# A change to a kernel

A Trainium2 kernel in raw Bass for eight cores. Each change is traced through the code before it is run; then its result is given, and at the end why.

## The inputs

From the reference program:

~~~python
D_MODEL = 2048
BATCH = 2
SEQ = 4096
DEPTH = 1
N_HEADS_MOBA = 8
HEAD_DIM_MOBA = 128
MOBA_BLOCK = 256
MOBA_TOPK = 3
MOBA_Q_CHUNK = 32
N_HEADS_RET = 8
HEAD_DIM_RET_QK = 128
HEAD_DIM_RET_V = 256
RET_CHUNK = 128
ROPE_BASE = 10000.0
N_GROUPS = 4
EXPERTS_PER_GROUP = 8
N_EXPERTS = N_GROUPS * EXPERTS_PER_GROUP
EXPERT_TOPK = 2
D_EXPERT = 512
RMS_EPS = 1e-6
GN_EPS = 1e-6
NEG_BIG = -1e30
W_MOBA = N_HEADS_MOBA * HEAD_DIM_MOBA
W_RET_QK = N_HEADS_RET * HEAD_DIM_RET_QK
W_RET_V = N_HEADS_RET * HEAD_DIM_RET_V
IN_SIZES = (W_MOBA, W_MOBA, W_MOBA, W_RET_QK, W_RET_QK, W_RET_V, W_RET_V, D_MODEL, D_MODEL)
N_IN = sum(IN_SIZES)
kernel_name = "hybrid_moba_retention_hmoe_block"
def setup_inputs(seed: int = 0) -> dict:
    key = jax.random.key(seed)
    ks = jax.random.split(key, 16)
    f = jnp.float32
    n = jax.random.normal
    return {
        "x": n(ks[0], (BATCH, SEQ, D_MODEL), f),
        "norm_mix_w": 1.0 + 0.05 * n(ks[1], (DEPTH, D_MODEL), f),
        "w_in": n(ks[2], (DEPTH, D_MODEL, N_IN), f) * D_MODEL ** -0.5,
        "ret_gn_w": 1.0 + 0.05 * n(ks[3], (DEPTH, W_RET_V), f),
        "w_branch_moba": n(ks[4], (DEPTH, W_MOBA, D_MODEL), f) * W_MOBA ** -0.5,
        "w_branch_ret": n(ks[5], (DEPTH, W_RET_V, D_MODEL), f) * W_RET_V ** -0.5,
        "w_out": n(ks[6], (DEPTH, D_MODEL, D_MODEL), f) * D_MODEL ** -0.5,
        "norm_ffn_w": 1.0 + 0.05 * n(ks[7], (DEPTH, D_MODEL), f),
        "w_router_group": n(ks[8], (DEPTH, D_MODEL, N_GROUPS), f) * D_MODEL ** -0.5,
        "b_router_group": 0.01 * n(ks[9], (DEPTH, N_GROUPS), f),
        "w_router_expert": n(ks[10], (DEPTH, N_GROUPS, D_MODEL, EXPERTS_PER_GROUP), f) * D_MODEL ** -0.5,
        "b_router_expert": 0.01 * n(ks[11], (DEPTH, N_GROUPS, EXPERTS_PER_GROUP), f),
        "w_expert_gate": n(ks[12], (DEPTH, N_EXPERTS, D_MODEL, D_EXPERT), f) * D_MODEL ** -0.5,
        "w_expert_up": n(ks[13], (DEPTH, N_EXPERTS, D_MODEL, D_EXPERT), f) * D_MODEL ** -0.5,
        "w_expert_down": n(ks[14], (DEPTH, N_EXPERTS, D_EXPERT, D_MODEL), f) * D_EXPERT ** -0.5,
        "norm_final_w": 1.0 + 0.05 * n(ks[15], (D_MODEL,), f),
    }
~~~

## The kernel

This version passes the check below. Parts that the changes do not touch are left out, as marked.

~~~python
from contextlib import ExitStack
import numpy as np
import ml_dtypes
import concourse.bass as bass
import concourse.mybir as mybir
from concourse.bass_utils import run_bass_kernel_spmd
F32 = mybir.dt.float32
BF16 = mybir.dt.bfloat16
I32 = mybir.dt.int32
AF = mybir.ActivationFunctionType
ALU = mybir.AluOpType
D = 2048
NSLOT = 4096
NOWN = 1024
OWN0 = NSLOT - NOWN
NH = 8
NEXP = 32
DEXP = 512
SCALE = 128.0 ** -0.5
# ... lines 20 to 30 stand in the diff
    pass
CUT = [0]
class Buf:
    __slots__ = ("name", "w", "r", "excl")
    def __init__(self, name, excl=False):
        self.name = name
        self.w = None
        self.r = {}
        self.excl = excl
class Sched:
# ... lines 41 to 46 left out
        self.cnt = {e: 0 for e in self.ENG}
        self.waited = {}
        self.dsem = {}
        self.dcnt = {}
        self.ninst = 0
    def _wait(self, x, tok):
        if tok is None:
            return
        if tok[0] == "dma":
            _, slot, val = tok
            key = (x, "dma", slot)
            if self.waited.get(key, 0) >= val:
                return
            self.eng[x].wait_ge(self.dsem[slot], val)
            self.waited[key] = val
        else:
            e, val = tok
            if e == x and x == "pe":
                return
            key = (x, e)
            if self.waited.get(key, 0) >= val:
                return
            self.eng[x].wait_ge(self.sem[e], val)
            self.waited[key] = val
    def _deps(self, x, reads, writes):
        for b in reads:
            self._wait(x, b.w)
            if b.excl:
                for t in b.r.values():
                    if t[0] != x:
                        self._wait(x, t)
        for b in writes:
            self._wait(x, b.w)
            for t in b.r.values():
                self._wait(x, t)
# ... lines 82 to 89 left out
    def op(self, x, fn, reads=(), writes=()):
        self._deps(x, reads, writes)
        ins = fn(self.eng[x])
        self.cnt[x] += 1
        ins.then_inc(self.sem[x], 1)
        tok = (x, self.cnt[x])
        self._commit(tok, reads, writes)
        self.ninst += 1
        return tok
    def dma(self, q, slot, out, in_, reads=(), writes=()):
        if slot not in self.dsem:
            self.dsem[slot] = self.nc.alloc_semaphore("d_" + slot)
            self.dcnt[slot] = 0
        self._deps(q, reads, writes)
        ins = self.eng[q].dma_start(out=out, in_=in_)
        self.dcnt[slot] += 16
        ins.then_inc(self.dsem[slot], 16)
        tok = ("dma", slot, self.dcnt[slot])
        self._commit(tok, reads, writes)
        self.ninst += 1
        return tok
    def barrier(self):
        for x in self.ENG:
            for e in self.ENG:
                if e != x and self.cnt[e] > 0:
                    self._wait(x, (e, self.cnt[e]))
            for slot, v in self.dcnt.items():
                self._wait(x, ("dma", slot, v))
def build(upto="full", debug=False, nheads=NH):
    nc = bass.Bass("TRN2", target_bir_lowering=False)
    S = Sched(nc)
    DECL.clear()
    early = upto in ("p0", "p1")
    def din(name, shape, dt=F32):
        DECL.append(name)
        return nc.dram_tensor(name, list(shape), dt, kind="ExternalInput")
# ... lines 126 to 138 left out
    if not early:
# ... lines 140 to 142 left out
        wr36_d = din("wr36", [D, 36]).ap()
        br36_d = din("br36", [1, 36])
        weg = din("weg", [NEXP, D, DEXP]).ap()
        weu = din("weu", [NEXP, D, DEXP]).ap()
        wed = din("wed", [NEXP, DEXP, D]).ap()
        nw2_d = din("nw2", [1, D])
        cst_d = din("cst", [128, NCST]).ap()
        cstb_d = din("cstb", [128, 256], BF16).ap()
        out = nc.dram_tensor("out", [NOWN, D], F32, kind="ExternalOutput").ap()
    hT_scr = nc.dram_tensor("hT_scr", [D, NSLOT], BF16).ap()
    oy_scr = nc.dram_tensor("oy_scr", [3072, NOWN], BF16).ap()
    hT_v = hT_scr.rearrange("(c p) s -> p c s", p=128)
# ... lines 155 to 177 stand in the diff
            S.barrier()
# ... lines 179 to 182 left out
    def dbg_out(name, shape, dt=F32):
# ... lines 184 to 186 left out
    pb = [nc.alloc_psum_tensor(f"pb{i}", [128, 512], F32) for i in range(8)]
    b_pb = [Buf(f"pb{i}", excl=True) for i in range(8)]
    def pbf(i):
        return pb[i][:, :].bitcast(BF16)
    def sb(name, shape, dt=F32):
        return nc.alloc_sbuf_tensor("s_" + name, list(shape), dt)
    ident = sb("ident", [128, 128], BF16); b_ident = Buf("ident")
# ... lines 194 to 199 left out
    def rms_tile(src_ap, b_src, junk, b_junk, st, b_st, j):
        S.op("act", lambda e: e.activation(out=junk[:, :], in_=src_ap, func=AF.Square,
                                           accum_out=st[:, 2 * j:2 * j + 1]),
             reads=[b_src], writes=[b_junk, b_st])
        S.op("act", lambda e: e.activation(out=st[:, 2 * j:2 * j + 1], in_=st[:, 2 * j:2 * j + 1],
                                           func=AF.Sqrt, scale=1.0 / D, bias=RMS_EPS),
             reads=[b_st], writes=[b_st])
        S.op("dve", lambda e: e.reciprocal(out=st[:, 2 * j + 1:2 * j + 2], in_=st[:, 2 * j:2 * j + 1]),
             reads=[b_st], writes=[b_st])
    tp_cnt = [0]
    def transpose_tile(hb, b_hb, dst_fn, b_dst_fn, banks=(0, 1, 2, 3, 4, 5, 6, 7)):
# ... lines 211 to 224 left out
    def tmp01(name, shape, dt=F32):
        UNIQ[0] += 1
        return es01.enter_context(nc.sbuf_tensor(f"t{UNIQ[0]}_" + name, list(shape), dt))
# ... lines 228 to 241 left out
    with ExitStack() as es:
        def tmp(name, shape, dt=F32):
            UNIQ[0] += 1
            return es.enter_context(nc.sbuf_tensor(f"t{UNIQ[0]}_" + name, list(shape), dt))
        xst = [tmp(f"xst{i}", [128, D]) for i in range(3)]; b_xst = [Buf(f"xst{i}") for i in range(3)]
        junk = tmp("junk0", [128, D], BF16); b_junk = Buf("junk")
        hb = [tmp(f"hb{i}", [128, D], BF16) for i in range(2)]; b_hb = [Buf(f"hb{i}") for i in range(2)]
        hTg = [tmp(f"hTg{i}", [128, 16, 512], BF16) for i in range(2)]
        b_hTgp = [[Buf(f"hTg{i}_{j}") for j in range(16)] for i in range(2)]
        st = tmp("st0", [128, 8]); b_st = [Buf(f"st{i}") for i in range(4)]
# ... lines 252 to 286 left out
    try:
      with ExitStack() as es:
        def tmp(name, shape, dt=F32):
            UNIQ[0] += 1
            return es.enter_context(nc.sbuf_tensor(f"t{UNIQ[0]}_" + name, list(shape), dt))
# ... lines 292 to 411 left out
        for h in range(nheads):
# ... lines 413 to 415 left out
            for g in range(8):
                own = g >= 6
# ... lines 418 to 425 stand in the diff
                os_ = slice((g - 6) * 512, (g - 5) * 512)
# ... lines 427 to 431 left out
                S.op("dve", lambda e: e.tensor_reduce(out=kms[:, 2 * g:2 * g + 2],
                                                      in_=pb[bk][:, :].rearrange("p (a b) -> p a b", b=256),
                                                      axis=mybir.AxisListType.X, op=ALU.add),
# ... lines 435 to 547 left out
            stc = [0]
# ... lines 549 to 555 stand in the diff
                                      pv=[(128 * a_, obanks[a_], False) for a_ in range(4)]))
                for qb in range(2):
                    i = 2 * P + qb
                    oa_, ob_ = obanks[2 * qb], obanks[2 * qb + 1]
# ... lines 560 to 641 left out
    b_xres = [Buf(f"xres{t}") for t in range(8)]
    sig_f = AF.Sigmoid
    if True:
        mixT = bufA; b_mixT = [Buf(f"mixT{i}") for i in range(2)]
        with ExitStack() as es:
            def tmp(name, shape, dt=F32):
                UNIQ[0] += 1
                return es.enter_context(nc.sbuf_tensor(f"t{UNIQ[0]}_" + name, list(shape), dt))
# ... lines 650 to 681 left out
            for fc in range(16):
# ... lines 683 to 690 stand in the diff
                    base = 4 * st_
# ... lines 692 to 718 left out
        x_scr = nc.dram_tensor("x_scr", [NOWN, D], F32).ap()
        h2_scr = nc.dram_tensor("h2_scr", [NOWN, D], BF16).ap()
        y_scr = nc.dram_tensor("y_scr", [2 * NOWN, D], F32).ap()
        b_xsc = [Buf(f"xsc{t}") for t in range(8)]
# ... lines 723 to 733 stand in the diff
        for e_ in range(NEXP):
            steps.append(("m", e_))
# ... lines 736 to 739 left out
        SORD = list(range(2, NWE)) + [0, 1] + list(range(NWE, NWB))
        SLOT = [SORD[i % NWB] for i in range(3 * len(steps))]
        def load_at(j, k):
            si, m = divmod(j, 3)
            kind, v = steps[si]
# ... lines 745 to 763 stand in the diff
            def load_wo(cg):
                k = cg % 2
# ... lines 766 to 774 left out
            for cg in range(4):
# ... lines 776 to 782 stand in the diff
                for t in range(8):
# ... lines 784 to 789 left out
                    S.op("dve", lambda e: e.tensor_tensor(out=xres[:, t, cg * 512:(cg + 1) * 512], in0=pb[bk][:, :],
# ... lines 791 to 800 stand in the diff
            BCR[bound] = nc.gpsimd.alloc_register(f"bc{bound}")
            nc.gpsimd.reg_mov(BCR[bound], bound)
        return BCR[bound]
    def idma(slot, reads, writes, bound, **kw):
        if slot not in S.dsem:
            S.dsem[slot] = nc.alloc_semaphore("d_" + slot)
            S.dcnt[slot] = 0
        S._deps("pool", reads, writes)
        if S.dcnt[slot]:
            S._wait("pool", ("dma", slot, S.dcnt[slot]))
        ins = nc.gpsimd.indirect_dma_start(bounds_check=bc_reg(bound), oob_is_err=False, **kw)
        S.dcnt[slot] += 16
# ... lines 813 to 842 stand in the diff
        h2T = [tmp(f"h2T{i}", [128, 16, 128], BF16) for i in range(2)]; b_h2T = [[Buf(f"h2T{i}_{j}") for j in range(4)] for i in range(2)]
        Ls = tmp("Ls", [128, 8, 36]); b_L = Buf("L")
        def n2_a(t):
# ... lines 846 to 857 stand in the diff
            hk = t % 2
            transpose_tile(hb[hk], b_hb[hk], lambda cq: h2T[hk][:, 4 * cq:4 * cq + 4, :],
# ... lines 860 to 868 left out
        for t in range(8):
# ... lines 870 to 875 stand in the diff
        Mb = tmp("Mb", [128, 8, 32], BF16); b_Mb = Buf("Mb")
        T32 = tmp("T32", [128, 8, 32]); b_T32 = Buf("T32")
# ... lines 878 to 883 stand in the diff
        def bl(ap, n):
            return ap.unsqueeze(2).to_broadcast([128, 8, n])
# ... lines 886 to 890 left out
        eidx = cst[:, 12:44]
        ones32 = cst[:, 44:76]
        iblk = cst[:, 76:76 + NB]
# ... lines 894 to 900 stand in the diff
        def v_(fn, eng="dve", extra=()):
            S.op(eng, fn, reads=rl + list(extra), writes=[b_R, b_sm])
# ... lines 903 to 946 left out
        tot = T32[:, 0, :]
        mov = T32[:, 1, :]
        inc = T32[:, 2, :]
# ... lines 950 to 957 stand in the diff
        vop(lambda e: e.tensor_tensor(out=OVT[:, :, :], in0=inc.unsqueeze(1).to_broadcast([128, NOV, 32]),
# ... lines 959 to 971 stand in the diff
                             (o_ + 2, bov.unsqueeze(1).to_broadcast([128, 8, 32]))):
                vop(lambda e: e.tensor_tensor(out=NE[:, :, :], in0=Mk[k][:, :, :], in1=src, op=ALU.mult), [b_Mk[k], b_POS, b_T32, b_cst], [b_NE])
                vop(lambda e: e.tensor_reduce(out=sm[:, dst, :], in_=NE[:, :, :], axis=AX, op=ALU.add), [b_NE], [b_sm])
            p_, e0, bo, jj, t_ = (sm[:, o_ + i, :] for i in range(5))
            rs_ = [b_sm]
            vop(lambda e: e.tensor_scalar(out=jj, in0=p_, scalar1=128.0, scalar2=None, op0=ALU.is_ge), rs_, [b_sm])
# ... lines 978 to 986 stand in the diff
        whi = tmp("whi", [128, 2, 8], BF16); wmid = tmp("wmid", [128, 2, 8], BF16); wf = tmp("wf", [128, 4, 16]); b_wf = Buf("wf")
# ... lines 988 to 991 left out
        vop(lambda e: e.tensor_tensor(out=wf[:, 3, :], in0=wsrc, in1=wf[:, 0, :], op=ALU.subtract), [b_sm, b_wf], [b_wf])
# ... lines 993 to 1019 stand in the diff
        rll = [b_LL, b_F1]
        fa, fb = F1[:, 0:NB], F1[:, NB:2 * NB]
        vop(lambda e: e.tensor_scalar(out=fa, in0=LL[:, NB:2 * NB], scalar1=0.0, scalar2=1048576.0, op0=ALU.is_equal, op1=ALU.mult), rll, [b_F1])
# ... lines 1023 to 1027 left out
        vop(lambda e: e.tensor_copy(out=oidx_t[:, :], in_=fa), [b_F1], [b_idx])
        vop(lambda e: e.tensor_copy(out=idx_t[:, :], in_=fb), [b_F1], [b_idx])
# ... lines 1030 to 1109 stand in the diff
                         reads=[b_pb[bk], b_wcol], writes=[b_ysb[i]])
# ... lines 1111 to 1121 stand in the diff
            UNIQ[0] += 1
            return es.enter_context(nc.sbuf_tensor(f"t{UNIQ[0]}_" + name, list(shape), dt))
# ... lines 1124 to 1155 stand in the diff
    f32 = np.float32
# ... lines 1157 to 1159 left out
    kk = np.arange(128)[:, None]; qq = np.arange(128)[None, :]
# ... lines 1161 to 1170 left out
    half = 64
# ... lines 1172 to 1194 left out
    cst = np.zeros((128, NCST), f32)
    cst[:, 0:4] = [4, 3, 2, 1]
# ... lines 1197 to 1207 stand in the diff
def make_in_maps(x, norm_mix_w, w_in, ret_gn_w, w_branch_moba, w_branch_ret, w_out, norm_ffn_w,
# ... lines 1209 to 1254 left out
~~~

## The check

Each version is built for the chip and then run in the instruction-level simulator with its race detector on. The run must end, and the outputs must be finite and agree with the reference within bounds. A version can fail by a data race, a semaphore race, a deadlock, NaN or inf, wrong values, a read of memory that it has not written, or a refusal by the build. The simulator fills memory that was never written with NaN and refuses most reads of bytes that still belong to an earlier tile.

## Change 1, to the kernel above

~~~diff
--- before.py
+++ after.py
@@ -20,11 +20,11 @@
 NEG = -30000.0
 RMS_EPS = 1e-6
 GN_EPS = 1e-6
-NOV = 15
+NOV = 12
 NWB = 9
 NWE = 5
-NPRE = 0
-NCST = 76 + 47 + 15 + 1 + 128 + 4
+NBLK = 2 * NEXP + NOV
+NCST = 76 + NBLK + NOV + 1 + 128 + 12
 DECL = []
 UNIQ = [0]
 class _Cut(Exception):
@@ -155,23 +155,8 @@
     b_scr = [Buf(f"scr{g}") for g in range(8)]
     b_oy = Buf("oy")
     if not early:
-        pcw = [nc.dram_tensor(f"pcw{m}", [NEXP * 512, 2048], BF16).ap() for m in range(3)]
-        PCW = [w_.rearrange("(e p q) n -> e p (q n)", p=128, q=4) for w_ in pcw]
-        MATS = (weg.rearrange("e (p c) n -> e p (c n)", p=128), weu.rearrange("e (p c) n -> e p (c n)", p=128),
-                wed.rearrange("e (p f) n -> e p (f n)", p=128))
-    b_pc = [Buf(f"pc{i}") for i in range(3 * NEXP)]
-    pcn = [0]
-    def precast(n):
-        for _ in range(n):
-            i = pcn[0]
-            if i >= NPRE:
-                return
-            pcn[0] += 1
-            e_, m = divmod(i, 3)
-            slot = f"pc{i % 8}"
-            if slot in S.dcnt:
-                S._wait("pool", ("dma", slot, S.dcnt[slot]))
-            S.dma("pool", slot, PCW[m][e_], MATS[m][e_], writes=[b_pc[i]])
+        MATS = (weg.rearrange("e (g p t) n -> e p g (t n)", p=128, t=2), weu.rearrange("e (g p t) n -> e p g (t n)", p=128, t=2),
+                wed.rearrange("e (q p) n -> e p q n", p=128))
     dbg = {}
     def cut(k):
         if CUT[0] == k:
@@ -418,8 +403,6 @@
                 gi = g % 2
                 if not (h > 0 and g < 2):
                     load_grp(g)
-                if g % 2 == 1 or g == 2:
-                    precast(1)
                 if h > 0 and g in (1, 2, 3):
                     (retA, retB, retC)[g - 1](h - 1)
                 gs_ = slice(g * 512, (g + 1) * 512)
@@ -549,7 +532,6 @@
             obanks = (2, 3, 6, 7)
             qkc = [0]
             for P in range(2):
-                precast(2 - P)
                 items = []
                 for kt in range(24):
                     items.append(dict(kt=kt, q0=512 * P, w=512, mask=("sel", kt // 2),
@@ -683,8 +665,6 @@
                 k = fc % 2
                 if fc + 1 < 16:
                     load_fc(fc + 1)
-                if fc % 4:
-                    precast(1)
                 for th in range(2):
                     ts_ = slice(th * 512, (th + 1) * 512)
                     st_ = (2 * fc + th) % 2
@@ -723,11 +703,12 @@
         b_h2 = [Buf(f"h2_{t}") for t in range(8)]
         Wbf = [bufA[:, 8 * i:8 * i + 8, :].rearrange("p a b -> p (a b)") for i in range(2)]
         Wbf += [nc.alloc_sbuf_tensor(f"s_Wbf{i}", [128, 8192], BF16)[:, :] for i in range(2, NWE)]
-        NB = NEXP + NOV
+        NB = NBLK
         b_Wbf = [Buf(f"Wbf{i}") for i in range(NWB)]
-        b_ovq = [[Buf(f"ovq{i}_{q}") for q in range(4)] for i in range(NWB)]
+        b_ovq = [[Buf(f"ovq{i}_{q}") for q in range(8)] for i in range(NWB)]
         idx_t = nc.alloc_sbuf_tensor("s_gidx", [128, NB], I32); oidx_t = nc.alloc_sbuf_tensor("s_oidx", [128, NB], I32)
-        wcol = nc.alloc_sbuf_tensor("s_wcol", [128, NB], F32); ovr = nc.alloc_sbuf_tensor("s_ovr", [128, 4 * NOV], I32)
+        wcol = nc.alloc_sbuf_tensor("s_wcol", [128, NB], F32); ovr8 = nc.alloc_sbuf_tensor("s_ovr8", [128, 8 * NOV], I32)
+        ovr4 = nc.alloc_sbuf_tensor("s_ovr4", [128, 4 * NOV], I32)
         b_idx = Buf("idx"); b_wcol = Buf("wcol"); b_ovr = Buf("ovr")
         steps = []
         ovn = 0
@@ -745,19 +726,35 @@
             if kind == "o":
                 load_ov(v, m, k)
                 return
-            i = 3 * v + m
-            if i < NPRE:
-                S.dma("sp", f"wl{k}", Wbf[k], PCW[m][v], reads=[b_pc[i]], writes=[b_Wbf[k]])
-            else:
-                S.dma("pool", f"wg{k}", Wbf[k], MATS[m][v], writes=[b_Wbf[k]])
-        es_x = ExitStack()
-        xres = es_x.enter_context(nc.sbuf_tensor("t_xres", [128, 8, D], F32))
+            parts = 4 if m == 2 else 8
+            S.dma("pool", f"wg{k}", Wbf[k].rearrange("p (g x) -> p g x", g=parts), MATS[m][v], writes=[b_Wbf[k]] + alias[k])
+        alias = {k: [] for k in range(NWB)}
+        xres = nc.alloc_sbuf_tensor("s_xres", [128, 8, D], F32)
+        for i in range(4):
+            Wbf.append(xres[:, 2 * i:2 * i + 2, :].rearrange("p a b -> p (a b)").bitcast(BF16))
+            alias[NWE + i] = [b_xres[2 * i], b_xres[2 * i + 1]]
+        es_c = ExitStack()
+        def ctmp(name, shape, dt=F32):
+            UNIQ[0] += 1
+            return es_c.enter_context(nc.sbuf_tensor(f"t{UNIQ[0]}_" + name, list(shape), dt))
+        wr36s = ctmp("wr36s", [128, 16, 36]); wr36b = ctmp("wr36b", [128, 16, 36], BF16); b_wr36 = Buf("wr36")
+        brB = ctmp("brB", [128, 36]); b_brB = Buf("brB")
+        nw2B = ctmp("nw2B", [128, D]); b_nw2B = Buf("nw2B")
+        cst = ctmp("cst", [128, NCST]); b_cst = Buf("cst")
+        cstb = ctmp("cstb", [128, 256], BF16); b_cstb = Buf("cstb")
         with ExitStack() as es:
             def tmp(name, shape, dt=F32):
                 UNIQ[0] += 1
                 return es.enter_context(nc.sbuf_tensor(f"t{UNIQ[0]}_" + name, list(shape), dt))
             for t in range(8):
                 S.dma("sp", f"xr{t}", xres[:, t, :], xs[OWN0 + t * 128:OWN0 + (t + 1) * 128, :], writes=[b_xres[t]])
+            S.dma("sp", "wr36", wr36s[:, :, :].rearrange("p (g t) n -> p g (t n)", t=2),
+                  wr36_d.rearrange("(g p t) n -> p g (t n)", p=128, t=2), writes=[b_wr36])
+            S.dma("sp", "brB", brB[:, :], bass.AP(br36_d, 0, [[0, 128], [1, 36]]), writes=[b_brB])
+            S.dma("sp", "nw2B", nw2B[:, :], bass.AP(nw2_d, 0, [[0, 128], [1, D]]), writes=[b_nw2B])
+            S.dma("sp", "cst", cst[:, :], cst_d[:, :], writes=[b_cst])
+            S.dma("sp", "cstb", cstb[:, :], cstb_d[:, :], writes=[b_cstb])
+            S.op("dve", lambda e: e.tensor_copy(out=wr36b[:, :, :], in_=wr36s[:, :, :]), reads=[b_wr36], writes=[b_wr36])
             stgW = [tmp(f"stgW{i}", [128, 4, 512]) for i in range(2)]; b_stgW = [Buf(f"stgW{i}") for i in range(2)]
             Wob = [tmp(f"Wob{i}", [128, 16, 512], BF16) for i in range(2)]; b_Wob = [[Buf(f"Wob{i}_{hf}") for hf in range(4)] for i in range(2)]
             sc = [0]
@@ -776,7 +773,6 @@
                 k = cg % 2
                 if cg + 1 < 4:
                     load_wo(cg + 1)
-                precast(2)
                 if cg == 2:
                     for m in range(2, NWE):
                         load_at(m - 2, m)
@@ -791,10 +787,8 @@
                                                           in1=xres[:, t, cg * 512:(cg + 1) * 512], op=ALU.add),
                          reads=[b_pb[bk], b_xres[t]], writes=[b_xres[t]])
             S.barrier()
-    if NPRE < 3 * NEXP:
-        OVW = tuple(w_.rearrange("e (p q c) n -> (e p q) (c n)", p=128, q=4) for w_ in (weg, weu, wed.rearrange("e f (h n) -> e (f h) n", h=4)))
-    else:
-        OVW = pcw
+    OVW = (weg.rearrange("e (g p t) n -> (e g p) (t n)", p=128, t=2), weu.rearrange("e (g p t) n -> (e g p) (t n)", p=128, t=2),
+           wed.rearrange("e (q p) n -> (e q p) n", p=128))
     BCR = {}
     def bc_reg(bound):
         if bound not in BCR:
@@ -813,30 +807,20 @@
         ins.then_inc(S.dsem[slot], 16)
         S._commit(("dma", slot, S.dcnt[slot]), reads, writes)
     def load_ov(s, m, k):
-        for q4 in range(4):
-            idma(f"ov{m}_{q4}", [b_ovr] + (b_pc if OVW is pcw and m == 0 and q4 == 0 else []), [b_Wbf[k]] if q4 == 0 else [],
-                 out=Wbf[k][:, 2048 * q4:2048 * (q4 + 1)], out_offset=None,
-                 in_=OVW[m], in_offset=bass.IndirectOffsetOnAxis(ap=ovr[:, 4 * s + q4:4 * s + q4 + 1], axis=0),
-                 bound=NEXP * 512 - 1)
-            b_ovq[k][q4].w = ("dma", f"ov{m}_{q4}", S.dcnt[f"ov{m}_{q4}"])
+        parts, w = (4, 2048) if m == 2 else (8, 1024)
+        ix = ovr4 if m == 2 else ovr8
+        for q in range(parts):
+            idma(f"ov{m}_{q}", [b_ovr], [b_Wbf[k]] + alias[k] if q == 0 else [],
+                 out=Wbf[k][:, w * q:w * (q + 1)], out_offset=None,
+                 in_=OVW[m], in_offset=bass.IndirectOffsetOnAxis(ap=ix[:, parts * s + q:parts * s + q + 1], axis=0),
+                 bound=NEXP * 128 * parts - 1)
+            b_ovq[k][q].w = ("dma", f"ov{m}_{q}", S.dcnt[f"ov{m}_{q}"])
     for j in range(NWE - 2, NWE):
         load_at(j, SLOT[j])
-    precast(12)
     with ExitStack() as es:
         def tmp(name, shape, dt=F32):
             UNIQ[0] += 1
             return es.enter_context(nc.sbuf_tensor(f"t{UNIQ[0]}_" + name, list(shape), dt))
-        wr36s = tmp("wr36s", [128, 16, 36]); wr36b = tmp("wr36b", [128, 16, 36], BF16); b_wr36 = Buf("wr36")
-        brB = tmp("brB", [128, 36]); b_brB = Buf("brB")
-        nw2B = tmp("nw2B", [128, D]); b_nw2B = Buf("nw2B")
-        cst = tmp("cst", [128, NCST]); b_cst = Buf("cst")
-        cstb = tmp("cstb", [128, 256], BF16); b_cstb = Buf("cstb")
-        S.dma("act", "wr36", wr36s[:, :, :], wr36_d.rearrange("(p c) n -> p c n", p=128), writes=[b_wr36])
-        S.dma("act", "brB", brB[:, :], bass.AP(br36_d, 0, [[0, 128], [1, 36]]), writes=[b_brB])
-        S.dma("act", "nw2B", nw2B[:, :], bass.AP(nw2_d, 0, [[0, 128], [1, D]]), writes=[b_nw2B])
-        S.dma("act", "cst", cst[:, :], cst_d[:, :], writes=[b_cst])
-        S.dma("act", "cstb", cstb[:, :], cstb_d[:, :], writes=[b_cstb])
-        S.op("dve", lambda e: e.tensor_copy(out=wr36b[:, :, :], in_=wr36s[:, :, :]), reads=[b_wr36], writes=[b_wr36])
         st = tmp("st2", [128, 8]); b_st = [Buf(f"st2_{i}") for i in range(4)]
         junk = tmp("junk2", [128, D], BF16); b_junk = Buf("junk2")
         hb = [tmp(f"hb2_{i}", [128, D], BF16) for i in range(2)]; b_hb = [Buf(f"hb2_{i}") for i in range(2)]
@@ -846,12 +830,13 @@
             j = t % 4
             hk = t % 2
             rms_tile(xres[:, t, :], b_xres[t], junk, b_junk, st, b_st[j], j)
-            S.op("dve", lambda e: e.scalar_tensor_tensor(out=hb[hk][:, :].rearrange("p (c q) -> p q c", c=16),
-                                                         in0=xres[:, t, :].rearrange("p (q c) -> p q c", c=16),
-                                                         scalar=st[:, 2 * j + 1:2 * j + 2],
-                                                         in1=nw2B[:, :].rearrange("p (q c) -> p q c", c=16),
-                                                         op0=ALU.mult, op1=ALU.mult),
-                 reads=[b_xres[t], b_st[j], b_nw2B], writes=[b_hb[hk]])
+            for w_ in range(2):
+                S.op("dve", lambda e: e.scalar_tensor_tensor(out=hb[hk][:, :].rearrange("p (g t q) -> p t g q", t=2, q=128)[:, w_, :, :],
+                                                             in0=xres[:, t, :].rearrange("p (g q t) -> p t g q", t=2, q=128)[:, w_, :, :],
+                                                             scalar=st[:, 2 * j + 1:2 * j + 2],
+                                                             in1=nw2B[:, :].rearrange("p (g q t) -> p t g q", t=2, q=128)[:, w_, :, :],
+                                                             op0=ALU.mult, op1=ALU.mult),
+                     reads=[b_xres[t], b_st[j], b_nw2B], writes=[b_hb[hk]])
             S.dma("act", f"h2s{hk}", h2_scr[t * 128:(t + 1) * 128, :], hb[hk][:, :], reads=[b_hb[hk]], writes=[b_h2[t]])
             S.dma("act", f"xsc{t}", x_scr[t * 128:(t + 1) * 128, :], xres[:, t, :], reads=[b_xres[t]], writes=[b_xsc[t]])
         def n2_b(t):
@@ -870,6 +855,8 @@
             if t + 1 < 8:
                 n2_a(t + 1)
             n2_b(t)
+        for j in range(NWE, NWB):
+            load_at(j, SLOT[j])
         AX = mybir.AxisListType.X
         R1 = tmp("R1", [128, 8, 128]); b_R = Buf("R1")
         Mk = [tmp(f"Mk{k}", [128, 8, 32]) for k in range(2)]; b_Mk = [Buf(f"Mk{k}") for k in range(2)]
@@ -878,6 +865,7 @@
         POS = tmp("POS", [128, 8, 32]); b_POS = Buf("POS")
         NE = tmp("NE", [128, 8, 32]); b_NE = Buf("NE")
         OVT = tmp("OVT", [128, NOV, 32]); b_OVT = Buf("OVT")
+        OVI = tmp("OVI", [128, NOV, 12]); ovp = tmp("ovp", [128, 2, NOV]); b_OVI = Buf("OVI")
         sm = tmp("sm", [128, 24, 8]); b_sm = Buf("sm")
         def vop(fn, reads=(), writes=(), eng="dve"):
             S.op(eng, fn, reads=reads, writes=writes)
@@ -894,7 +882,8 @@
         scol = cst[:, 76 + NB:76 + NB + NOV]
         pcol = cst[:, 76 + NB + NOV:77 + NB + NOV]
         iota128 = cst[:, 77 + NB + NOV:77 + NB + NOV + 128]
-        pq4 = cst[:, 77 + NB + NOV + 128:81 + NB + NOV + 128]
+        pq8 = cst[:, 77 + NB + NOV + 128:85 + NB + NOV + 128]
+        pq4 = cst[:, 85 + NB + NOV + 128:89 + NB + NOV + 128]
         tri = cstb[:, 0:128]
         onesb = cstb[:, 128:256]
         rl = [b_R, b_L, b_cst, b_sm]
@@ -950,8 +939,8 @@
         bov = T32[:, 3, :]
         rt_ = [b_T32, b_NE, b_cst]
         vop(lambda e: e.tensor_tensor(out=tot, in0=NE[:, 7, :], in1=T32[:, 7, :], op=ALU.add), rt_, [b_T32])
-        vop(lambda e: e.tensor_scalar(out=mov, in0=tot, scalar1=128.0, scalar2=None, op0=ALU.is_gt), rt_, [b_T32])
-        for m in range(2, 8):
+        vop(lambda e: e.tensor_scalar(out=mov, in0=tot, scalar1=256.0, scalar2=None, op0=ALU.is_gt), rt_, [b_T32])
+        for m in range(3, 8):
             vop(lambda e: e.scalar_tensor_tensor(out=mov, in0=tot, scalar=128.0 * m, in1=mov, op0=ALU.is_gt, op1=ALU.add), rt_, [b_T32])
         vop(lambda e: e.tensor_tensor_scan(out=inc, data0=ones32, data1=mov, initial=0.0, op0=ALU.mult, op1=ALU.add), rt_, [b_T32])
         vop(lambda e: e.tensor_tensor(out=bov, in0=inc, in1=mov, op=ALU.subtract), rt_, [b_T32])
@@ -959,13 +948,14 @@
                                       in1=scol.unsqueeze(2).to_broadcast([128, NOV, 32]), op=ALU.is_le), rt_, [b_OVT])
         ovf = sm[:, 10:12, :].rearrange("p a b -> p (a b)")[:, 0:NOV]
         S.op("dve", lambda e: e.tensor_reduce(out=ovf, in_=OVT[:, :, :], axis=AX, op=ALU.add), reads=[b_OVT], writes=[b_sm])
-        OVI = OVT[:, 0:2, :].rearrange("p a b -> p (a b)")[:, 0:4 * NOV].rearrange("p (a b) -> p a b", b=4)
-        ovp = OVT[:, 2, 0:NOV]
-        vop(lambda e: e.tensor_scalar(out=ovp, in0=ovf, scalar1=float(NEXP), scalar2=1048576.0, op0=ALU.is_ge, op1=ALU.mult), [b_sm], [b_OVT])
-        vop(lambda e: e.scalar_tensor_tensor(out=ovp, in0=ovf, scalar=512.0, in1=ovp, op0=ALU.mult, op1=ALU.add), [b_sm, b_OVT], [b_OVT])
-        vop(lambda e: e.tensor_tensor(out=OVI, in0=ovp.unsqueeze(2).to_broadcast([128, NOV, 4]),
-                                      in1=pq4.unsqueeze(1).to_broadcast([128, NOV, 4]), op=ALU.add), [b_OVT, b_cst], [b_OVT])
-        vop(lambda e: e.tensor_copy(out=ovr[:, :], in_=OVI.rearrange("p a b -> p (a b)")), [b_OVT], [b_ovr])
+        ob_ = [b_sm, b_OVI, b_cst]
+        vop(lambda e: e.tensor_scalar(out=ovp[:, 0, :], in0=ovf, scalar1=float(NEXP), scalar2=1048576.0, op0=ALU.is_ge, op1=ALU.mult), ob_, [b_OVI])
+        vop(lambda e: e.scalar_tensor_tensor(out=ovp[:, 1, :], in0=ovf, scalar=512.0, in1=ovp[:, 0, :], op0=ALU.mult, op1=ALU.add), ob_, [b_OVI])
+        vop(lambda e: e.scalar_tensor_tensor(out=ovp[:, 0, :], in0=ovf, scalar=1024.0, in1=ovp[:, 0, :], op0=ALU.mult, op1=ALU.add), ob_, [b_OVI])
+        for o8, n8, pqx, dst_ in ((0, 8, pq8, ovr8), (1, 4, pq4, ovr4)):
+            vop(lambda e: e.tensor_tensor(out=OVI[:, :, 0:n8], in0=ovp[:, o8, :].unsqueeze(2).to_broadcast([128, NOV, n8]),
+                                          in1=pqx.unsqueeze(1).to_broadcast([128, NOV, n8]), op=ALU.add), ob_, [b_OVI])
+            vop(lambda e: e.tensor_copy(out=dst_[:, :].rearrange("p (a b) -> p a b", b=n8), in_=OVI[:, :, 0:n8]), ob_, [b_ovr])
         for k in range(2):
             o_ = 12 + 5 * k
             for dst, src in ((o_, POS[:, :, :]), (o_ + 1, eidx.unsqueeze(1).to_broadcast([128, 8, 32])),
@@ -978,9 +968,10 @@
             for m in range(2, 8):
                 vop(lambda e: e.scalar_tensor_tensor(out=jj, in0=p_, scalar=128.0 * m, in1=jj, op0=ALU.is_ge, op1=ALU.add), rs_, [b_sm])
             vop(lambda e: e.scalar_tensor_tensor(out=p_, in0=jj, scalar=-128.0, in1=p_, op0=ALU.mult, op1=ALU.add), rs_, [b_sm])
-            vop(lambda e: e.tensor_scalar(out=t_, in0=jj, scalar1=0.0, scalar2=None, op0=ALU.is_equal), rs_, [b_sm])
+            vop(lambda e: e.tensor_scalar(out=t_, in0=jj, scalar1=1.0, scalar2=None, op0=ALU.is_le), rs_, [b_sm])
             vop(lambda e: e.tensor_tensor(out=bo, in0=bo, in1=jj, op=ALU.add), rs_, [b_sm])
-            vop(lambda e: e.tensor_scalar(out=bo, in0=bo, scalar1=float(NEXP - 1), scalar2=None, op0=ALU.add), rs_, [b_sm])
+            vop(lambda e: e.tensor_scalar(out=bo, in0=bo, scalar1=float(2 * NEXP - 2), scalar2=None, op0=ALU.add), rs_, [b_sm])
+            vop(lambda e: e.scalar_tensor_tensor(out=e0, in0=jj, scalar=float(NEXP), in1=e0, op0=ALU.mult, op1=ALU.add), rs_, [b_sm])
             vop(lambda e: e.tensor_tensor(out=e0, in0=e0, in1=bo, op=ALU.subtract), rs_, [b_sm])
             vop(lambda e: e.tensor_tensor(out=e0, in0=e0, in1=t_, op=ALU.mult), rs_, [b_sm])
             vop(lambda e: e.tensor_tensor(out=bo, in0=bo, in1=e0, op=ALU.add), rs_, [b_sm])
@@ -993,27 +984,29 @@
         vop(lambda e: e.tensor_copy(out=fl(wmid), in_=wf[:, 3, :]), [b_wf], [b_wf])
         vop(lambda e: e.tensor_copy(out=wf[:, 1, :], in_=fl(wmid)), [b_wf], [b_wf])
         vop(lambda e: e.tensor_tensor(out=wf[:, 2, :], in0=wf[:, 3, :], in1=wf[:, 1, :], op=ALU.subtract), [b_wf], [b_wf])
-        OHL = [tmp(f"OHL{i}", [128, 128], BF16) for i in range(2)]; b_OHL = [Buf(f"OHL{i}") for i in range(2)]
-        RV_ = [tmp(f"RVx{i}", [128, 5 * NB], BF16) for i in range(2)]; b_RV_ = [Buf(f"RVx{i}") for i in range(2)]
-        n_ = 0
+        OHL = hb[0][:, :].rearrange("p (a b) -> p a b", b=128); b_OHL = b_hb[0]
+        EQ = tmp("EQ", [128, 16, NB], BF16); b_EQ = Buf("EQ")
+        RVx = [tmp(f"RVx{k}", [128, 8, 5, NB], BF16) for k in range(2)]; b_RVx = [Buf(f"RVx{k}") for k in range(2)]
+        vals = tmp("vals", [128, 16, 5]); lh = tmp("lh", [128, 2, 16]); b_vals = Buf("vals")
         for k in range(2):
-            o_ = 12 + 5 * k
+            vop(lambda e: e.tensor_copy(out=lh[:, 0, 8 * k:8 * k + 8], in_=sm[:, 12 + 5 * k, :]), [b_sm], [b_vals])
+            vop(lambda e: e.tensor_copy(out=lh[:, 1, 8 * k:8 * k + 8], in_=sm[:, 14 + 5 * k, :]), [b_sm], [b_vals])
+        vop(lambda e: e.tensor_scalar(out=vals[:, :, 0], in0=eidx[:, 0:16], scalar1=128.0, scalar2=None, op0=ALU.mult), [b_cst], [b_vals])
+        vop(lambda e: e.tensor_copy(out=vals[:, :, 1], in_=pcol.to_broadcast([128, 16])), [b_cst], [b_vals])
+        vop(lambda e: e.tensor_copy(out=vals[:, :, 2:5].rearrange("p a b -> p b a"), in_=wf[:, 0:3, :]), [b_wf], [b_vals])
+        vop(lambda e: e.tensor_tensor(out=OHL[:, :, :], in0=iota128.unsqueeze(1).to_broadcast([128, 16, 128]),
+                                      in1=lh[:, 0, :].unsqueeze(2).to_broadcast([128, 16, 128]), op=ALU.is_equal), [b_cst, b_vals], [b_OHL])
+        vop(lambda e: e.tensor_tensor(out=EQ[:, :, :], in0=iblk.unsqueeze(1).to_broadcast([128, 16, NB]),
+                                      in1=lh[:, 1, :].unsqueeze(2).to_broadcast([128, 16, NB]), op=ALU.is_equal), [b_cst, b_vals], [b_EQ])
+        for k in range(2):
+            vop(lambda e: e.tensor_tensor(out=RVx[k][:, :, :, :], in0=EQ[:, 8 * k:8 * k + 8, :].unsqueeze(2).to_broadcast([128, 8, 5, NB]),
+                                          in1=vals[:, 8 * k:8 * k + 8, :].unsqueeze(3).to_broadcast([128, 8, 5, NB]), op=ALU.mult),
+                [b_EQ, b_vals], [b_RVx[k]])
             for t in range(8):
-                r = n_ % 2
-                lo = sm[:, o_, t:t + 1]
-                hi = sm[:, o_ + 2, t:t + 1]
-                S.op("dve", lambda e: e.tensor_scalar(out=OHL[r][:, :], in0=iota128, scalar1=lo, scalar2=None, op0=ALU.is_equal),
-                     reads=[b_cst, b_sm], writes=[b_OHL[r]])
-                S.op("dve", lambda e: e.tensor_scalar(out=RV_[r][:, 0:NB], in0=iblk, scalar1=hi, scalar2=128.0 * (t + 8 * k),
-                                                      op0=ALU.is_equal, op1=ALU.mult), reads=[b_cst, b_sm], writes=[b_RV_[r]])
-                for vi, sc_ in ((1, pcol), (2, wf[:, 0, 8 * k + t:8 * k + t + 1]), (3, wf[:, 1, 8 * k + t:8 * k + t + 1]),
-                                (4, wf[:, 2, 8 * k + t:8 * k + t + 1])):
-                    S.op("dve", lambda e: e.tensor_scalar(out=RV_[r][:, vi * NB:(vi + 1) * NB], in0=iblk, scalar1=hi, scalar2=sc_,
-                                                          op0=ALU.is_equal, op1=ALU.mult),
-                         reads=[b_cst, b_sm, b_wf], writes=[b_RV_[r]])
-                S.op("pe", lambda e: e.matmul(pb[2][:, 0:5 * NB], lhsT=OHL[r][:, :], rhs=RV_[r][:, :], start=(n_ == 0), stop=(n_ == 15)),
-                     reads=[b_OHL[r], b_RV_[r]], writes=[b_pb[2]])
-                n_ += 1
+                n_ = 8 * k + t
+                S.op("pe", lambda e: e.matmul(pb[2][:, 0:5 * NB], lhsT=OHL[:, n_, :], rhs=RVx[k][:, t, :, :].rearrange("p a b -> p (a b)"),
+                                              start=(n_ == 0), stop=(n_ == 15)),
+                     reads=[b_OHL, b_RVx[k]], writes=[b_pb[2]])
         LL = tmp("LL", [128, 5 * NB]); b_LL = Buf("LL")
         F1 = tmp("F1", [128, 2 * NB]); b_F1 = Buf("F1")
         vop(lambda e: e.tensor_copy(out=LL[:, :], in_=pb[2][:, 0:5 * NB]), [b_pb[2]], [b_LL])
@@ -1030,80 +1023,81 @@
         vop(lambda e: e.tensor_tensor(out=LL[:, 3 * NB:4 * NB], in0=LL[:, 3 * NB:4 * NB], in1=LL[:, 4 * NB:5 * NB], op=ALU.add), [b_LL], [b_LL])
         vop(lambda e: e.tensor_tensor(out=wcol[:, :], in0=LL[:, 2 * NB:3 * NB], in1=LL[:, 3 * NB:4 * NB], op=ALU.add), [b_LL], [b_wcol])
         S.barrier()
-    es_x.close()
-    Wbf += [nc.alloc_sbuf_tensor(f"s_Wbf{i}", [128, 8192], BF16)[:, :] for i in range(NWE, NWB)]
-    for j in range(NWE, NWB):
-        load_at(j, SLOT[j])
+    es_c.close()
     with ExitStack() as es:
         def tmp(name, shape, dt=F32):
             UNIQ[0] += 1
             return es.enter_context(nc.sbuf_tensor(f"t{UNIQ[0]}_" + name, list(shape), dt))
-        Xg = [tmp(f"Xg{i}", [128, D], BF16) for i in range(2)]; b_Xg = [Buf(f"Xg{i}") for i in range(2)]
+        NXG = 4
+        Xg = [tmp(f"Xg{i}", [128, D], BF16) for i in range(NXG)]; b_Xg = [Buf(f"Xg{i}") for i in range(NXG)]
         XT = [tmp(f"XT{i}", [128, 16, 128], BF16) for i in range(2)]; b_XT = [[Buf(f"XT{i}_{j}") for j in range(2)] for i in range(2)]
         ysb = [tmp(f"ysb{i}", [128, D]) for i in range(2)]; b_ysb = [Buf(f"ysb{i}") for i in range(2)]
-        silt = tmp("silt", [128, 512]); b_silt = Buf("silt")
-        actb = tmp("actb", [128, 512], BF16); b_actb = Buf("actb")
-        actT = tmp("actT", [128, 4, 128], BF16); b_actT = Buf("actT")
-        for i in range(2):
-            S.op("pool", lambda e: e.memset(Xg[i][:, :], 0.0), writes=[b_Xg[i]])
-        b_y = Buf("yscr")
-        def blk(si):
-            kind, v = steps[si]
-            return v if kind == "m" else NEXP + v
-        def gather(si):
-            b = blk(si)
-            i = si % 2
+        silt = [tmp(f"silt{i}", [128, 512]) for i in range(2)]; b_silt = [Buf(f"silt{i}") for i in range(2)]
+        actb = [tmp(f"actb{i}", [128, 512], BF16) for i in range(2)]; b_actb = [Buf(f"actb{i}") for i in range(2)]
+        actT = [tmp(f"actT{i}", [128, 4, 128], BF16) for i in range(2)]; b_actT = [Buf(f"actT{i}") for i in range(2)]
+        for i in range(NXG):
+            S.op("dve", lambda e: e.memset(Xg[i][:, :], 0.0), writes=[b_Xg[i]])
+        units = []
+        for si, (kind, v) in enumerate(steps):
+            if kind == "m":
+                units.append((si, v, False))
+                units.append((si, NEXP + v, True))
+            else:
+                units.append((si, 2 * NEXP + v, True))
+        NU = len(units)
+        NS = len(steps)
+        xl = [0]
+        def gather(u):
+            if u >= NU:
+                return
+            b = units[u][1]
+            i = u % NXG
             idma(f"gx{i}", [b_idx] + b_h2, [b_Xg[i]], out=Xg[i][:, :], out_offset=None, in_=h2_scr[:, :],
                  in_offset=bass.IndirectOffsetOnAxis(ap=idx_t[:, b:b + 1], axis=0), bound=NOWN - 1)
-        def xpose(si):
-            i = si % 2
+        def xpose(u):
+            i = u % 2
+            g_ = u % NXG
             for hf in range(2):
                 tp = pbf(hf)[:, 0:1024].rearrange("p (a b) -> p a b", b=128)
                 for c in range(8):
                     cc_ = 8 * hf + c
-                    S.op("pe", lambda e: e.transpose(out=tp[:, c, :], in_=Xg[i][:, cc_ * 128:(cc_ + 1) * 128], identity=ident[:, :]),
-                         reads=[b_Xg[i], b_ident], writes=[b_pb[hf]])
+                    S.op("pe", lambda e: e.transpose(out=tp[:, c, :], in_=Xg[g_][:, cc_ * 128:(cc_ + 1) * 128], identity=ident[:, :]),
+                         reads=[b_Xg[g_], b_ident], writes=[b_pb[hf]])
                 if hf == 0:
                     S.op("act", lambda e: e.copy(out=XT[i][:, 0:8, :], in_=tp), reads=[b_pb[hf]], writes=[b_XT[i][hf]])
                 else:
                     S.op("dve", lambda e: e.tensor_copy(out=XT[i][:, 8:16, :], in_=tp), reads=[b_pb[hf]], writes=[b_XT[i][hf]])
-        ybk = [0]
-        NS = len(steps)
-        gather(0)
-        gather(1)
-        xpose(0)
-        for si in range(NS):
-            i = si % 2
-            b = blk(si)
-            kg, ku, kd = SLOT[3 * si:3 * si + 3]
-            wg_v = Wbf[kg].rearrange("p (c n) -> p c n", n=512)
-            wu_v = Wbf[ku].rearrange("p (c n) -> p c n", n=512)
-            wd_v = Wbf[kd].rearrange("p (f n) -> p f n", n=2048)
-            for kk, wv, bk in ((kg, wg_v, 2), (ku, wu_v, 3)):
+        def gateup(u):
+            i = u % 2
+            kg, ku, kd = SLOT[3 * units[u][0]:3 * units[u][0] + 3]
+            for kk, bk in ((kg, 2 + 2 * i), (ku, 3 + 2 * i)):
+                wv = Wbf[kk].rearrange("p (c n) -> p c n", n=512)
                 for c in range(16):
                     S.op("pe", lambda e: e.matmul(pb[bk][:, :], lhsT=XT[i][:, c, :], rhs=wv[:, c, :], start=(c == 0), stop=(c == 15)),
                          reads=[b_XT[i][c // 8], b_Wbf[kk]] + b_ovq[kk], writes=[b_pb[bk]])
-            S.op("act", lambda e: e.activation(out=silt[:, :], in_=pb[2][:, :], func=AF.Silu), reads=[b_pb[2]], writes=[b_silt])
-            S.op("dve", lambda e: e.tensor_tensor(out=actb[:, :].rearrange("p (q f) -> p f q", q=4),
-                                                  in0=pb[3][:, :].rearrange("p (f q) -> p f q", q=4),
-                                                  in1=silt[:, :].rearrange("p (f q) -> p f q", q=4), op=ALU.mult),
-                 reads=[b_pb[3], b_silt], writes=[b_actb])
-            if si + 1 < NS:
-                xpose(si + 1)
-            if si + 2 < NS:
-                gather(si + 2)
-            tp4 = pbf(4)[:, 0:512].rearrange("p (a b) -> p a b", b=128)
+            S.op("act", lambda e: e.activation(out=silt[i][:, :], in_=pb[2 + 2 * i][:, :], func=AF.Silu),
+                 reads=[b_pb[2 + 2 * i]], writes=[b_silt[i]])
+            S.op("dve", lambda e: e.tensor_tensor(out=actb[i][:, :], in0=pb[3 + 2 * i][:, :], in1=silt[i][:, :], op=ALU.mult),
+                 reads=[b_pb[3 + 2 * i], b_silt[i]], writes=[b_actb[i]])
+        def turn(u):
+            i = u % 2
+            bk = 2 + 2 * i
+            tp4 = pbf(bk)[:, 0:512].rearrange("p (a b) -> p a b", b=128)
             for q in range(4):
-                S.op("pe", lambda e: e.transpose(out=tp4[:, q, :], in_=actb[:, q * 128:(q + 1) * 128], identity=ident[:, :]),
-                     reads=[b_actb, b_ident], writes=[b_pb[4]])
-            S.op("act", lambda e: e.copy(out=actT[:, :, :], in_=tp4), reads=[b_pb[4]], writes=[b_actT])
+                S.op("pe", lambda e: e.transpose(out=tp4[:, q, :], in_=actb[i][:, q * 128:(q + 1) * 128], identity=ident[:, :]),
+                     reads=[b_actb[i], b_ident], writes=[b_pb[bk]])
+            S.op("act", lambda e: e.copy(out=actT[i][:, :, :], in_=tp4), reads=[b_pb[bk]], writes=[b_actT[i]])
+        def down(u):
+            i = u % 2
+            si, b, last = units[u]
+            kd = SLOT[3 * si + 2]
+            wd_v = Wbf[kd].rearrange("p (f n) -> p f n", n=2048)
             for cg in range(4):
-                bk = 5 + ybk[0] % 3
-                ybk[0] += 1
+                bk = 6 + cg % 2
                 for q in range(4):
-                    S.op("pe", lambda e: e.matmul(pb[bk][:, :], lhsT=actT[:, q, :], rhs=wd_v[:, q, cg * 512:(cg + 1) * 512],
+                    S.op("pe", lambda e: e.matmul(pb[bk][:, :], lhsT=actT[i][:, q, :], rhs=wd_v[:, q, cg * 512:(cg + 1) * 512],
                                                   start=(q == 0), stop=(q == 3)),
-                         reads=[b_actT, b_Wbf[kd]] + b_ovq[kd], writes=[b_pb[bk]])
+                         reads=[b_actT[i], b_Wbf[kd]] + b_ovq[kd], writes=[b_pb[bk]])
                 ys = ysb[i][:, cg * 512:(cg + 1) * 512]
                 if cg % 2 == 0:
                     S.op("dve", lambda e: e.tensor_scalar(out=ys, in0=pb[bk][:, :], scalar1=wcol[:, b:b + 1], scalar2=None, op0=ALU.mult),
@@ -1111,11 +1105,38 @@
                 else:
                     S.op("act", lambda e: e.activation(out=ys, in_=pb[bk][:, :], func=AF.Copy, scale=wcol[:, b:b + 1]),
                          reads=[b_pb[bk], b_wcol], writes=[b_ysb[i]])
-            if si + 3 < NS:
+            if last:
                 for j in range(3 * si + 9, 3 * si + 12):
-                    load_at(j, SLOT[j])
+                    if j < 3 * NS:
+                        load_at(j, SLOT[j])
+                    else:
+                        xload(SLOT[j - 9])
             idma(f"sy{i}", [b_idx, b_ysb[i]], [], out=y_scr[:, :], out_offset=bass.IndirectOffsetOnAxis(ap=oidx_t[:, b:b + 1], axis=0),
                  in_=ysb[i][:, :], in_offset=None, bound=2 * NOWN - 1)
+        xfin = {}
+        def xload(k):
+            for half in range(2):
+                t = xl[0]
+                if t >= 8:
+                    return
+                xl[0] += 1
+                ap = Wbf[k].bitcast(F32)[:, half * D:(half + 1) * D]
+                bx = Buf(f"xf{t}")
+                S.dma("sp", f"xf{t}", ap, x_scr[t * 128:(t + 1) * 128, :], reads=[b_xsc[t]], writes=[b_Wbf[k], bx] if half == 0 else [bx])
+                xfin[t] = (ap, bx)
+        for u in range(NXG):
+            gather(u)
+        xpose(0)
+        for u in range(NU + 1):
+            if u < NU:
+                gateup(u)
+            if u >= 1:
+                turn(u - 1)
+                gather(u + NXG - 1)
+            if u + 1 < NU:
+                xpose(u + 1)
+            if u >= 1:
+                down(u - 1)
         S.barrier()
     with ExitStack() as es:
         def tmp(name, shape, dt=F32):
@@ -1124,32 +1145,33 @@
         junk = tmp("junk3", [128, D], BF16); b_junk = Buf("junk3")
         nwfB = tmp("nwfB", [128, D]); b_nwf = Buf("nwf")
         S.dma("act", "nwf", nwfB[:, :], bass.AP(nwf_d, 0, [[0, 128], [1, D]]), writes=[b_nwf])
-        xt = [tmp(f"xt{i}", [128, D]) for i in range(3)]; b_xt = [Buf(f"xt{i}") for i in range(3)]
-        y0 = [tmp(f"y0{i}", [128, D]) for i in range(3)]; b_y0 = [Buf(f"y0{i}") for i in range(3)]
-        y1 = [Wbf[i].bitcast(F32)[:, 0:D] for i in range(3)]; b_y1 = [Buf(f"y1{i}") for i in range(3)]
+        nf = 4
+        y0 = [tmp(f"y0{i}", [128, D]) for i in range(nf)]; b_y0 = [Buf(f"y0{i}") for i in range(nf)]
+        y1 = [tmp(f"y1{i}", [128, D]) for i in range(nf - 1)]; b_y1 = [Buf(f"y1{i}") for i in range(nf - 1)]
         st = tmp("st3", [128, 8]); b_st = [Buf(f"st3_{i}") for i in range(4)]
         def fin_load(t):
-            k = t % 3
-            r = slice(t * 128, (t + 1) * 128)
-            S.dma("sp", f"fx{k}", xt[k][:, :], x_scr[r, :], reads=[b_xsc[t]], writes=[b_xt[k]])
-            S.dma("sp", f"fy{k}", y0[k][:, :], y_scr[r, :], writes=[b_y0[k]])
-            S.dma("sp", f"fz{k}", y1[k], y_scr[NOWN + t * 128:NOWN + (t + 1) * 128, :], writes=[b_y1[k]])
-        for t in range(2):
+            k = t % nf
+            k1 = t % (nf - 1)
+            S.dma("sp", f"fy{k}", y0[k][:, :], y_scr[t * 128:(t + 1) * 128, :], writes=[b_y0[k]])
+            S.dma("act", f"fz{k1}", y1[k1][:, :], y_scr[NOWN + t * 128:NOWN + (t + 1) * 128, :], writes=[b_y1[k1]])
+        for t in range(nf - 2):
             fin_load(t)
         for t in range(8):
-            if t + 2 < 8:
-                fin_load(t + 2)
+            if t + nf - 2 < 8:
+                fin_load(t + nf - 2)
             j = t % 4
-            k = t % 3
-            S.op("dve", lambda e: e.tensor_tensor(out=xt[k][:, :], in0=xt[k][:, :], in1=y0[k][:, :], op=ALU.add),
-                 reads=[b_xt[k], b_y0[k]], writes=[b_xt[k]])
-            S.op("pool", lambda e: e.tensor_tensor(out=xt[k][:, :], in0=xt[k][:, :], in1=y1[k], op=ALU.add),
-                 reads=[b_xt[k], b_y1[k]], writes=[b_xt[k]])
-            rms_tile(xt[k][:, :], b_xt[k], junk, b_junk, st, b_st[j], j)
-            S.op("dve", lambda e: e.scalar_tensor_tensor(out=y0[k][:, :], in0=xt[k][:, :], scalar=st[:, 2 * j + 1:2 * j + 2],
+            k = t % nf
+            k1 = t % (nf - 1)
+            xa, bx = xfin[t]
+            S.op("pool", lambda e: e.tensor_tensor(out=y1[k1][:, :], in0=xa, in1=y1[k1][:, :], op=ALU.add),
+                 reads=[bx, b_y1[k1]], writes=[b_y1[k1]])
+            S.op("dve", lambda e: e.tensor_tensor(out=xa, in0=y0[k][:, :], in1=y1[k1][:, :], op=ALU.add),
+                 reads=[b_y0[k], b_y1[k1]], writes=[bx])
+            rms_tile(xa, bx, junk, b_junk, st, b_st[j], j)
+            S.op("dve", lambda e: e.scalar_tensor_tensor(out=y0[k][:, :], in0=xa, scalar=st[:, 2 * j + 1:2 * j + 2],
                                                          in1=nwfB[:, :], op0=ALU.mult, op1=ALU.mult),
-                 reads=[b_xt[k], b_st[j], b_nwf], writes=[b_y0[k]])
-            S.dma("act", f"out{k}", out[t * 128:(t + 1) * 128, :], y0[k][:, :], reads=[b_y0[k]])
+                 reads=[bx, b_st[j], b_nwf], writes=[b_y0[k]])
+            S.dma("sp", f"out{k}", out[t * 128:(t + 1) * 128, :], y0[k][:, :], reads=[b_y0[k]])
         S.barrier()
     return nc, dbg
 def host_consts(qi):
@@ -1197,11 +1219,13 @@
     cst[:, 4:12] = [8, 7, 6, 5, 4, 3, 2, 1]
     cst[:, 12:44] = np.arange(32)
     cst[:, 44:76] = 1.0
-    cst[:, 76:123] = np.arange(47)
-    cst[:, 123:138] = np.arange(15)
-    cst[:, 138] = np.arange(128) + 1
-    cst[:, 139:267] = np.arange(128)
-    cst[:, 267:271] = 4 * np.arange(128)[:, None] + np.arange(4)[None, :]
+    o = 76
+    cst[:, o:o + NBLK] = np.arange(NBLK); o += NBLK
+    cst[:, o:o + NOV] = np.arange(NOV); o += NOV
+    cst[:, o] = np.arange(128) + 1; o += 1
+    cst[:, o:o + 128] = np.arange(128); o += 128
+    cst[:, o:o + 8] = np.arange(128)[:, None] + 128 * np.arange(8)[None, :]; o += 8
+    cst[:, o:o + 4] = np.arange(128)[:, None] + 128 * np.arange(4)[None, :]
     c["cst"] = cst
     c["cstb"] = np.concatenate([(kk < qq).astype(f32), np.ones((128, 128), f32)], axis=1).astype(bf)
     return c
~~~

### Trace

1. Hunks in order.
- Constants: NOV 15 to 12, NBLK = 76, NCST = 76+76+12+1+128+12 = 305.
- precast, PCW and their Bufs go. MATS is re-laid out.
- Five precast calls are removed.
- b_ovq has eight entries per slot; ovr is split into ovr8 and ovr4.
- xres becomes permanent and Wbf[5..8] alias it. The cst, nw2B and router tiles move to es_c and load on sp.
- OVW and load_ov use 8 or 4 parts.
- n2_a writes hb in two halves. load_at(5..8) moves ahead of routing.
- Routing arithmetic covers two main blocks per expert. One-hot tiles OHL, EQ and RVx are batched.
- The expert loop becomes units with Xg x4, banks 2/3 or 4/5, and down in 6/7. xload brings x back.
- The final phase has y0 x4 and y1 x3. host_consts is rewritten.

2. Do the constant offsets match? iblk is 76..151, scol 152..163, pcol 164, iota 165..292. pq8 starts at 77+76+12+128 = 293, pq4 at 301, and the end is 305. The host writes the same sequence with `o`. They agree.

3. Do the weights meet the activations in the same row order? MATS puts row 256g+2p+t at partition p, chunk 2g+t. hb position (g,t,q) takes x[256g+2q+t], and the transpose of chunk 2g+t places q on partitions. wr36 is loaded through the same (g p t) split. wed uses q*128+p, and actb is no longer permuted. All consistent. The casting loads are issued from pool, which the Trainium skill's DMA page requires for a cast.

4. Is block arithmetic right? Position 130: jj=1, so e0 = 32+e, t_=1, and bo becomes 32+e. Position 300: jj=2, bo = bov+2+62 = 64+bov, t_=0. mov counts tot>256, then m=3..7, so tot=257 gives 1. Is NOV=12 enough? If an expert gets at most 1024 rows (the routing lines are partly omitted), it gives 6 blocks, each costing at least 128 rows after the first 257. Two such experts give 12 and use 1794 of 2048 rows; 254 remain and give none. Enough.

5. Overflow indices: ovp[1] = 512*ovf+flag is made before ovp[0] is overwritten with 1024*ovf+flag. For expert 31, p=127, part 7: 31744+127+896 = 32767, the bound. For m=2: 15872+127+384 = 16383, also the bound.

6. Do early loads read ovr before it is written? j=5..8 are steps 1 and 2, in slots 5..8. Lines 736-739, which insert "o" steps, are left out. In the passing version an overflow step there could have left those first-used slots unfilled by a skipped expert, which argues against it without proving it. For a main step, writes include alias, so pool waits for the readers of b_xres.

7. One-hot matmul: values 128*n up to 1920 and pcol up to 128 are exact in bf16. rhs is 5*76 = 380 columns, inside one bank. OHL occupies hb[0] as 16*128 = 2048 bf16, with b_OHL = b_hb[0]; the DVE write therefore waits for the h2s0 read and the transposes. vals index 8k+t matches lh.

8. Unit loop. NU = 32*2+12 = 76 if all 12 overflow steps exist.
- u=0: gateup(0) uses banks 2/3, then xpose(1).
- u=1: gateup(1) uses 4/5, turn(0) uses bank 2, gather(4) goes to Xg[0] after xpose(0) read it, xpose(2) follows, then down(0) in 6/7.
- u=2: gateup(2) returns to bank 2 and must wait for the act copy of turn(0), through b_pb[2].
- A main unit u with block NEXP + v is last: j=3si+9.. reuses slots 3si.., and gateup(u+1) already issued reads other slots.
- u=76: turn(75), down(75).

Every wait names an instruction issued earlier in program order, so no cycle forms.

9. Overflow parts q>=1 carry no write dependency. Pool waits at q=0 for b_Wbf[k]'s readers before issuing the rest, and PE reads all b_ovq. xload takes halves 0..7 from the last three steps' slots; half 1 carries no b_Wbf, but sp issued half 0 after the same wait. Eight tiles need four slots, and nine are released. Covered.

10. Space. xres is now never freed and es_c overlaps two scopes, so the totals need bytes per partition. The Trainium skill's SBUF page gives 224 KiB less 16 KiB of descriptor scratch, about 208 KiB = 212992.
Permanent, printed: Wbf[0..1] in bufA 32768, Wbf[2..4] 49152, xres 65536, ident 256. The tables are idx, oidx and wcol at 304 each, ovr8 384 and ovr4 192, together 1488. Sum 149200.
es_c: 2304+1152+144+8192+1220+512 = 13524. Running sum 162724.

11. w_out scope: stgW 16384 and Wob 32768 give 211876. It is 1116 below the limit, with lines 194-199 unseen. It may fit.

12. Routing scope on top of 162724:
- st 32, junk2 4096, hb 8192, h2T 8192, Ls 1152: 21664.
- R1 4096, Mk 2048, Mb 512, T32, POS and NE 3072: 31392.
- OVT 1536, OVI 576, ovp 96, sm 768: 34368.
- whi and wmid 64, wf 256: 34688.
- EQ 16*76*2 = 2432, RVx 2*8*5*76*2 = 12160: 49280.
- vals 320, lh 128, LL 1520, F1 608: 51856.

Total 214580, over by 1588 before any omitted tile. `S.barrier()` and the close of es come only after F1, so none of these is freed in between.

13. Expert scope: Xg 16384, XT 8192, ysb 16384, silt 4096, actb 2048, actT 2048 = 49152; with 149200 that is 198352. Fits.

14. Final scope, where es_c is closed: junk3 4096, nwfB 8192, `y0` 4*8192 = 32768, `y1` 3*8192 = 24576, st 32 = 69664. With 149200 the total is 218864, or 5872 over. The old scope held 148516+61472 = 209988, because y1 lived inside Wbf. The new y1 is separate while Wbf and xres stay allocated. The excess is larger than any rounding of "about 208".

15. Weighing. Layouts, indices, banks and waits close in the printed lines; the step order at 736-739 stays unseen. Two scopes exceed the usable SBUF, routing by about 1.6 KB and the final one by about 5.9 KB, independent of schedule. Allocation happens while building, so a refusal would precede any simulated instruction. The doubt is whether the builder's limit is that figure; at a full 224 KiB both scopes would fit. The forecast is that the build refuses for lack of space.

Verdict before the run: the build refuses it (chance of passing: 27 in 100).

### Result

The version was refused by the build.

~~~text
AssertionError: ran out of SBUF while allocating tensor t127_LL (dt.float32[128, 380]); need 1520B, have 160B (base=229184, top=229344)
  line 1271, in kernel: _NC_CACHE["full"] = build("full")[0]
  line 1010, in build: LL = tmp("LL", [128, 5 * NB]); b_LL = Buf("LL")
  line 823, in tmp: return es.enter_context(nc.sbuf_tensor(f"t{UNIQ[0]}_" + name, list(shape), dt))
~~~

## Why change 1 failed

Another version passed the same check. Against the failing version (the hunks that bear on the fault; 2 others are left out):

~~~diff
--- before.py
+++ after.py
@@ -1007,8 +1007,8 @@
                 S.op("pe", lambda e: e.matmul(pb[2][:, 0:5 * NB], lhsT=OHL[:, n_, :], rhs=RVx[k][:, t, :, :].rearrange("p a b -> p (a b)"),
                                               start=(n_ == 0), stop=(n_ == 15)),
                      reads=[b_OHL, b_RVx[k]], writes=[b_pb[2]])
-        LL = tmp("LL", [128, 5 * NB]); b_LL = Buf("LL")
-        F1 = tmp("F1", [128, 2 * NB]); b_F1 = Buf("F1")
+        LL = junk[:, :].bitcast(F32)[:, 0:5 * NB]; b_LL = b_junk
+        F1 = junk[:, :].bitcast(F32)[:, 5 * NB:7 * NB]; b_F1 = b_junk
         vop(lambda e: e.tensor_copy(out=LL[:, :], in_=pb[2][:, 0:5 * NB]), [b_pb[2]], [b_LL])
         rll = [b_LL, b_F1]
         fa, fb = F1[:, 0:NB], F1[:, NB:2 * NB]
@@ -1114,12 +1114,14 @@
             idma(f"sy{i}", [b_idx, b_ysb[i]], [], out=y_scr[:, :], out_offset=bass.IndirectOffsetOnAxis(ap=oidx_t[:, b:b + 1], axis=0),
                  in_=ysb[i][:, :], in_offset=None, bound=2 * NOWN - 1)
         xfin = {}
+        xslots = []
         def xload(k):
             for half in range(2):
                 t = xl[0]
                 if t >= 8:
                     return
                 xl[0] += 1
+                xslots.append(k)
                 ap = Wbf[k].bitcast(F32)[:, half * D:(half + 1) * D]
                 bx = Buf(f"xf{t}")
                 S.dma("sp", f"xf{t}", ap, x_scr[t * 128:(t + 1) * 128, :], reads=[b_xsc[t]], writes=[b_Wbf[k], bx] if half == 0 else [bx])
@@ -1145,15 +1147,16 @@
         junk = tmp("junk3", [128, D], BF16); b_junk = Buf("junk3")
         nwfB = tmp("nwfB", [128, D]); b_nwf = Buf("nwf")
         S.dma("act", "nwf", nwfB[:, :], bass.AP(nwf_d, 0, [[0, 128], [1, D]]), writes=[b_nwf])
-        nf = 4
-        y0 = [tmp(f"y0{i}", [128, D]) for i in range(nf)]; b_y0 = [Buf(f"y0{i}") for i in range(nf)]
-        y1 = [tmp(f"y1{i}", [128, D]) for i in range(nf - 1)]; b_y1 = [Buf(f"y1{i}") for i in range(nf - 1)]
+        nf = 5
+        free = [k for k in range(NWB) if k not in xslots]
+        y0 = [Wbf[k].bitcast(F32)[:, 0:D] for k in free]; b_y0 = [Buf(f"y0{i}") for i in range(nf)]
+        y1 = [Wbf[k].bitcast(F32)[:, D:2 * D] for k in free]; b_y1 = [Buf(f"y1{i}") for i in range(nf)]
         st = tmp("st3", [128, 8]); b_st = [Buf(f"st3_{i}") for i in range(4)]
         def fin_load(t):
             k = t % nf
-            k1 = t % (nf - 1)
-            S.dma("sp", f"fy{k}", y0[k][:, :], y_scr[t * 128:(t + 1) * 128, :], writes=[b_y0[k]])
-            S.dma("act", f"fz{k1}", y1[k1][:, :], y_scr[NOWN + t * 128:NOWN + (t + 1) * 128, :], writes=[b_y1[k1]])
+            k1 = k
+            S.dma("sp", f"fy{k}", y0[k], y_scr[t * 128:(t + 1) * 128, :], writes=[b_y0[k]])
+            S.dma("act", f"fz{k1}", y1[k1], y_scr[NOWN + t * 128:NOWN + (t + 1) * 128, :], writes=[b_y1[k1]])
         for t in range(nf - 2):
             fin_load(t)
         for t in range(8):
~~~

The builder reports `t127_LL` needing 1520B with 160B left. `NB` rose from 47 to `NBLK` = 76, so `LL` grew from 5\*47\*4 = 940 to 1520 bytes. The larger growth is the batched one-hot. `RVx`, two tiles of 8\*5\*76\*2, takes 12160 bytes where `RV_` took 940, and `EQ` adds 2432.

Printed tiles live in the routing scope with `LL` and `F1` sum to 214580 bytes, against 199072 in the passing kernel. Those 15508 fewer bytes are what protected its own `LL` and `F1`. Before `LL` the printed sum is 212452 and the reported base is 229184. The difference of 16732 is likely the 16384-byte descriptor scratch named in the Trainium skill's SBUF page plus 348 bytes beyond the printed tiles; the message does not split it.

The repair places `LL` and `F1` in `junk`: 7\*76\*4 = 2128 of its 4096 bytes. `b_LL = b_junk` and `b_F1 = b_junk` keep the ordering with the earlier writes of `junk`. This removes the demand and silences nothing. The rule, that simultaneously open tiles must fit below top=229344, comes from the message.

On a chip. The build refuses this version, so no program exists and nothing reaches a chip.

The trace in hindsight. The forecast was right. Step 12 decided it: "Total 214580" recounts exactly, and the build stopped in that scope.

Step 15 doubts the limit with "at a full 224 KiB both scopes would fit". That holds only if little but the printed tiles takes space. The reported top, 229344, is 32 bytes short of 229376, and the routing scope did not fit below it, because 16732 bytes beyond the printed tiles were already taken. That doubt about the limit is settled. Step 11's tight w_out scope did build.

Step 14's second excess, from a total of 218864 bytes, was never reached (not run). The passing version lacks it: `y0` and `y1` lie in the five `Wbf` slots outside `xslots`.

Step 6 rests on left-out step order and partly on the passing version. Step 4's row limit rests on omitted routing.

To carry over. When a change keeps a large buffer allocated for good and batches small per-iteration tiles into whole-scope ones, add up in bytes every tile open at the end of each later scope, with the 16 KiB scratch counted.
